# A change to a kernel

A Trainium2 kernel in raw Bass. Each change is traced through the code before it is run; then its result is given, and at the end why.

## The inputs

From the reference program:

~~~python
D_MODEL = 1024
BATCH = 1
SEQ = 4096
DEPTH = 1
HEAD_DIM = 64
SB_WIDTH = D_MODEL // 2
SB_HEADS = SB_WIDTH // HEAD_DIM
LRU_WIDTH = D_MODEL // 4
LRU_BLOCKS = LRU_WIDTH // HEAD_DIM
XA_WIDTH = D_MODEL // 4
XA_HEADS = XA_WIDTH // HEAD_DIM
D_MIX = SB_WIDTH + LRU_WIDTH + XA_WIDTH
N_MEM = 256
CONV_WIDTH = 4
LRU_C = 8.0
Q_BLOCK = 128
EPS = 1e-6
IN_SPLITS = (SB_WIDTH, SB_WIDTH, SB_WIDTH, SB_WIDTH, LRU_WIDTH, LRU_WIDTH, XA_WIDTH, XA_WIDTH)
D_IN = 4 * SB_WIDTH + 2 * LRU_WIDTH + 2 * XA_WIDTH
kernel_name = 'hymba_style_stickbreak_rglru_memxattn'
_drawn_inputs = setup_inputs
def setup_inputs(seed: int = 0) -> dict:
    key = jax.random.key(seed)
    ks = jax.random.split(key, 20)
    f32 = jnp.float32
    def gain(k, shape):
        return 1.0 + 0.02 * jax.random.normal(k, shape, f32)
    u = jax.random.uniform(ks[12], (DEPTH, LRU_WIDTH), f32, minval=0.9, maxval=0.999)
    a0 = u ** (1.0 / LRU_C)
    return {
        'x': jax.random.normal(ks[0], (BATCH, SEQ, D_MODEL), f32),
        'mem': jax.random.normal(ks[1], (BATCH, N_MEM, D_MODEL), f32),
        'norm_g': gain(ks[2], (DEPTH, D_MODEL)),
        'w_in': jax.random.normal(ks[3], (DEPTH, D_MODEL, D_IN), f32) * D_MODEL ** -0.5,
        'sb_q_g': gain(ks[4], (DEPTH, HEAD_DIM)),
        'sb_k_g': gain(ks[5], (DEPTH, HEAD_DIM)),
        'conv_w': jax.random.normal(ks[6], (DEPTH, CONV_WIDTH, LRU_WIDTH), f32) * CONV_WIDTH ** -0.5,
        'conv_b': 0.01 * jax.random.normal(ks[7], (DEPTH, LRU_WIDTH), f32),
        'w_rg': jax.random.normal(ks[8], (DEPTH, LRU_BLOCKS, HEAD_DIM, HEAD_DIM), f32) * HEAD_DIM ** -0.5,
        'b_rg': 0.01 * jax.random.normal(ks[9], (DEPTH, LRU_WIDTH), f32),
        'w_ig': jax.random.normal(ks[10], (DEPTH, LRU_BLOCKS, HEAD_DIM, HEAD_DIM), f32) * HEAD_DIM ** -0.5,
        'b_ig': 0.01 * jax.random.normal(ks[11], (DEPTH, LRU_WIDTH), f32),
        'lru_lambda': jnp.log(a0) - jnp.log1p(-a0),
        'xa_q_g': gain(ks[13], (DEPTH, HEAD_DIM)),
        'xa_k_g': gain(ks[14], (DEPTH, HEAD_DIM)),
        'mem_g': gain(ks[15], (DEPTH, D_MODEL)),
        'w_mem_kv': jax.random.normal(ks[16], (DEPTH, D_MODEL, 2 * XA_WIDTH), f32) * D_MODEL ** -0.5,
        'w_out': jax.random.normal(ks[17], (DEPTH, D_MIX, D_MODEL), f32) * D_MIX ** -0.5,
    }
def setup_inputs(seed=0):
    import zlib
    import numpy as np
    out = dict(_drawn_inputs(seed))
    spreads = {}
    factors = {'norm_g': 5.681,
     'sb_q_g': 8.0,
     'sb_k_g': 8.0,
     'conv_b': 12.635,
     'b_rg': 64.0,
     'b_ig': 64.0,
     'xa_q_g': 8.0,
     'xa_k_g': 8.0,
     'mem_g': 8.0}
    for name, (base, spread) in spreads.items():
        noise = np.random.default_rng([zlib.crc32(name.encode()), seed]).standard_normal(out[name].shape)
        drawn = base * np.exp(spread * noise) if base else spread * noise
        out[name] = __import__('jax').numpy.asarray(drawn.astype(out[name].dtype))
    for name, factor in factors.items():
        out[name] = (out[name] * factor).astype(out[name].dtype)
    return out
~~~

## The kernel

This version passes the check below. Parts that the changes do not touch are left out, as marked.

~~~python
from contextlib import ExitStack
import numpy as np
import concourse.bass as bass
from concourse import mybir
F32 = mybir.dt.float32
F16 = mybir.dt.float16
BF16 = mybir.dt.bfloat16
I32 = mybir.dt.int32
U32 = mybir.dt.uint32
ALU = mybir.AluOpType
ACT = mybir.ActivationFunctionType
AX = mybir.AxisListType
RMAX = bass.bass_isa.ReduceOp.max
P = 128
# ... lines 15 to 17 left out
WTOP = 2.0 ** 14
# ... lines 19 to 21 left out
QTOP = 2.0 ** 11
def hybrid_layer(nc, x, x_turned, mem, w_in_g, w_out_g, w_kv_v, per_partition, gain_rows, gate_blocks, out):
    S, D = x.shape[1], x.shape[2]
    NT = S // P
    KD = D // P
    GC = 512
    HD = 64
    HS = D // 2 // HD
    HX = D // 4 // HD
    NM = mem.shape[1]
    MT = NM // P
    LW = D // 4
    LH = LW // P
    TAPS = 4
    KT = 2
    ZSCALE = HD ** -0.5
    HALF = P // 2
    HW = P
    SEG = HW + 1
    HB = HS // 2
    G_Q, G_K, G_V, G_SG, G_LRU, G_XA = range(6)
    ORDER = [G_Q, G_K, G_XA, G_LRU, G_SG, G_V]
    OC = D // GC
    x_t = x[0].rearrange("(t p) d -> t p d", p=P)
    out_t = out[0].rearrange("(t p) d -> t p d", p=P)
# ... lines 47 to 54 left out
    with ctx:
# ... lines 56 to 65 left out
        wo_pair = sb("wo_pair", [P, OC, 2, KD, GC], F16)
        fail_g = sb("fail_and_take", [P, HS * SEG + HS * HW + HX * NM + 2 * GC])
        fail = fail_g[:, 0:HS * SEG].rearrange("p (h s) -> p h s", s=SEG)
        take = fail_g[:, HS * SEG:HS * SEG + HS * HW].rearrange("p (h s) -> p h s", s=HW)
        at = HS * SEG + HS * HW
# ... lines 71 to 73 left out
        xy = sb("xy", [P, D])
# ... lines 75 to 79 left out
        x_res = spare[:, KD * GC - D:KD * GC]
        y_hi = sb("y_hi", [P, KD, P], F16)
        y_lo = sb("y_lo", [P, KD, P], F16)
# ... lines 83 to 85 left out
        lx_raw = sb("lx_raw", [P, LW])
        v_sb = sb("v_sb", [P, 2, 2, GC], F16)
        k_t = sb("k_t", [P, 2, 2, HS // 2, HALF + P], F16)
        q_t = sb("q_t", [P, 2, HS // 2, P], F16)
        xq_t = sb("xq_t", [P, 2, HX // 2, P], F16)
        gate = sb("gate", [P, 2, D])
        turned = sb("turned", [P, 2, 2 * HB, P], F16)
        squares = turned[:, 0, :, :].rearrange("p c t -> p (c t)").bitcast(F32)
        mk_t = sb("mk_t", [P, 2, HX // 2, NM], F16)
        mv_pair = sb("mv_pair", [P, 2, MT, HX * HD], F16)
# ... lines 96 to 104 left out
        halves = spare[:, 0:D].bitcast(F16).rearrange("p (a c) -> p a c", a=2)
        y_halves = spare[:, D:2 * D].bitcast(F16).rearrange("p (a c) -> p a c", a=2)
        xq_halves = spare[:, 2 * D:2 * D + LW].bitcast(F16).rearrange("p (a c) -> p a c", a=2)
        rs_diag = spare[:, 2 * D + LW:2 * D + LW + P]
        h_sb = spare[:, KD * GC - D - LW:KD * GC - D].rearrange("p (h t) -> p h t", t=P)
        ident = sb("ident", [P, P])
# ... lines 111 to 116 left out
        at = 2 * KD + LH * TAPS
# ... lines 118 to 125 left out
        near_scale = few(2)
        past_scale = few(2)
# ... lines 128 to 150 left out
        carry = sb("carry", [P, 2, HS])
# ... lines 152 to 154 left out
        left = few(HS)
# ... lines 156 to 165 left out
        y_top = few(1)
        y_un = sb("y_un", [P, 2, OC])
# ... lines 168 to 185 left out
        bank = [ctx.enter_context(nc.psum_tensor(f"bank{i}", [P, GC], F32)) for i in range(8)]
        PROJ = bank[0:2]
        SCORE = bank[2:4]
        TURN = bank[4:6]
        SMALL = bank[6]
# ... lines 191 to 200 left out
        out_done = [sem(f"out_done{c}") for c in range(OC)]
        qk_turned = sem("qk_turned")
        w_turned = sem("w_turned")
        p_turned = sem("p_turned")
        y_turned = sem("y_turned")
# ... lines 206 to 208 left out
        stored = sem("stored")
        kept = {k: sem(k + "_kept") for k in ("q", "k", "v", "gate", "carry")}
        seen_made = sem("seen_made")
        masks_copied = sem("masks_copied")
# ... lines 213 to 221 left out
        zeroed = sem("zeroed")
# ... lines 223 to 246 left out
        mv_made = sem("mv_made")
        passed = sem("passed")
        alone = ("Pool", "SP")
        def have(eng, signal, tile, each=1, short=0, ahead_of_loop=False):
            if not isinstance(tile, int) or tile >= 0:
                eng.wait_ge(signal, each * (tile + 1) - short)
                if ahead_of_loop or (not isinstance(tile, int) and eng.engine.name in alone):
                    eng.sem_inc(passed, 1)
        def have_dma(eng, signal, tile):
            have(eng, signal, tile, 16)
# ... lines 257 to 264 left out
        def have_turned(eng, signal, tile):
            have(eng, signal, tile, 32)
        def stages(n):
# ... lines 268 to 273 stand in the diff
            with eng.Fori(1, NT // 2 - 1) as pair:
                body(2 * pair, 0)
# ... lines 276 to 309 left out
        def _(sp):
# ... lines 311 to 330 left out
            def keep(name, dst, src, tile, ready):
                for signal in ready:
                    have(sp, signal, tile)
# ... lines 334 to 348 stand in the diff
                if B:
                    have_dma(sp, kept["q"], n - 2)
# ... lines 351 to 356 left out
                if X and not (isinstance(n, int) and n < 0):
                    have(sp, s["y_low"], n - 2)
                    have(sp, s["x_sq"], n)
                    sp.dma_start(xy[:, :], x_t[n + 1]).then_inc(x_loaded, 16)
                    have(sp, s["x_lo_done"], n)
                    sp.dma_start(x_t32[:, :, :], x_turned[n + 1]).then_inc(xt_loaded, 16)
                if isinstance(n, int) and n == 0:
                    for c in range(4, CH):
                        load_chunk(c)
# ... lines 366 to 380 stand in the diff
                    have_dma(sp, kept["q"], n - 1)
# ... lines 382 to 397 left out
                if A:
# ... lines 399 to 402 left out
                    have(sp, s["heads"], n - 1)
                    have_dma(sp, v_back_old, n - 1)
# ... lines 405 to 414 stand in the diff
                                 (carry[:, 0, :], carry_kept[i]), (x_res, out_t[i])):
                    sp.dma_start(dst, src).then_inc(far_loaded, 16)
                with sp.Fori(0, n_steps) as j:
                    key = nc.s_assert_within(i - 1 - j, 0, NT - 2)
                    sp.dma_start(k_t[:, 0, :, :, HALF:], k_kept[key]).then_inc(far_kv, 16)
# ... lines 420 to 422 left out
                sp.dma_start(out_t[i], x_res).then_inc(far_stored, 16)
# ... lines 424 to 426 left out
        def _(pool):
# ... lines 428 to 432 left out
            def band_masks():
                pool.wait_ge(zeroed, 2)
                by_head = restart[:, :].rearrange("p (h s) -> p h s", s=SEG)
                pool.memset(by_head[:, :, HW:SEG], 1.0)
                pool.affine_select(out=by_head[:, :, HALF:HW], in_=by_head[:, :, HALF:HW], compare_op=ALU.is_gt, fill=1.0,
                                   base=0, pattern=[[0, HB], [-1, HALF]], channel_multiplier=1)
                pool.affine_select(out=seen[:, :], in_=seen[:, :], compare_op=ALU.is_gt, fill=0.0, base=0,
                                   pattern=[[-1, HALF]], channel_multiplier=1).then_inc(seen_made, 1)
            def memory_rows():
                pool.wait_ge(m_sq, MT)
                pool.tensor_scalar(rs_m[:, 0:MT], ss_m[:, 0:MT], 1.0 / D, EPS, ALU.mult, ALU.add).then_inc(m_mid, 1)
                pool.wait_ge(m_mid, 1)
                pool.tensor_tensor(rs_m[:, 0:MT], rs_m[:, 0:MT], mhalf_c[:, :].to_broadcast([P, MT]), ALU.pow
                                   ).then_inc(m_rs, 1)
            def memory_heads():
                pool.wait_ge(m_kv_sum, MT)
                pool.tensor_scalar(rs_m[:, :], ss_m[:, :], 1.0 / HD, EPS, ALU.mult, ALU.add).then_inc(m_mid, 1)
                pool.wait_ge(m_mid, 2)
                pool.tensor_tensor(rs_m[:, :], rs_m[:, :], mhalf_c[:, :].to_broadcast([P, MT * HX]), ALU.pow
                                   ).then_inc(m_rs, 1)
# ... lines 453 to 468 stand in the diff
                        pool.wait_ge(w_step, GAIN_STEPS)
                    pool.tensor_tensor(k_raw[:, :, :], k_raw[:, :, :], k_gain[:, :].unsqueeze(1).to_broadcast([P, HS, HD]),
# ... lines 471 to 473 left out
                    pool.tensor_scalar(rs[:, :], ss[:, :], 1.0 / HD, EPS, ALU.mult, ALU.add).then_inc(s["rs_mid"], 1)
# ... lines 475 to 477 left out
                if isinstance(n, int) and n == 1:
                    pool.wait_ge(w_lo, CH)
                    pool.memset(h_sb, 0.0).then_inc(zeroed, 1)
                    pool.wait_ge(zeroed, 4)
                if B:
                    have(pool, s["gates_read"], n - 1)
                    have(pool, s["conv"], n - 1, TAPS)
                    pool.tensor_tensor(in_g[:, :, :], in_g[:, :, :], xc[:, :, :], ALU.mult).then_inc(s["ui_done"], 1)
# ... lines 486 to 491 stand in the diff
                    pool.tensor_scalar(rs_x[:, :], ss_x[:, :], 1.0 / D / XTOP ** 2, EPS / XTOP ** 2, ALU.mult, ALU.add
# ... lines 493 to 495 left out
                if first:
                    memory_heads()
                    pool.wait_ge(w_sum, CH)
                    pool.memset(k_t[:, 0, :, :, 0:HALF], 0.0).then_inc(zeroed, 1)
# ... lines 500 to 506 left out
        def _(act):
            def memory_rows():
                act.wait_ge(mem_loaded, 16)
                for m in range(MT):
                    act.activation(mem_t[:, 0:D // NM, :].rearrange("p k m -> p (k m)"), mem_raw[:, m, :], ACT.Square,
                                   accum_out=ss_m[:, m:m + 1]).then_inc(m_sq, 1)
                    act.wait_ge(m_sq, m + 1)
# ... lines 514 to 534 left out
            def chunk_high(c, part=None):
# ... lines 536 to 543 left out
                for i, ks in enumerate(pieces(c)):
                    if part not in (None, i):
                        continue
                    dst = w_pair[:, ORDER[c], 0, ks, :] if c < 6 else wo_pair[:, c - 6, 0, ks, :]
                    factor = g_scaled[:, c % 2, i:i + 1] if c < 6 else g_scaled[:, c % 2, 0:1]
                    act.activation(dst, stage[STAGE[c]][:, ks, :], ACT.Copy, scale=factor).then_inc(w_hi, 1)
# ... lines 550 to 554 left out
            def body(n, p):
# ... lines 556 to 567 stand in the diff
                    last.then_inc(s["k_halo"], 1)
                if A:
# ... lines 570 to 572 left out
                    act.activation(q_raw[:, :, :], PROJ[0][:, :].rearrange("p (h d) -> p h d", d=HD), ACT.Copy,
                                   scale=unscale[:, G_Q:G_Q + 1])
                    act.activation(squares, PROJ[0][:, :], ACT.Square, scale=unscale[:, G_Q:G_Q + 1]
                                   ).then_inc(s["q_read"], 1)
# ... lines 577 to 591 stand in the diff
                    act.activation(k_raw[:, :, :], PROJ[1][:, :].rearrange("p (h d) -> p h d", d=HD), ACT.Copy,
                                   scale=unscale[:, G_K:G_K + 1])
# ... lines 594 to 602 left out
                if A:
# ... lines 604 to 607 left out
                    act.activation(xq_raw[:, :, :], PROJ[0][:, 0:HX * HD].rearrange("p (h d) -> p h d", d=HD), ACT.Copy,
                                   scale=u)
                    act.activation(squares[:, 0:HX * HD], PROJ[0][:, 0:HX * HD], ACT.Square, scale=u)
                    act.activation(gate[:, p, D - HX * HD:D], PROJ[0][:, HX * HD:GC], ACT.Sigmoid, scale=u
                                   ).then_inc(s["xa_read"], 1)
# ... lines 613 to 623 stand in the diff
                    if isinstance(n, int) and n == 1:
                        act.wait_ge(mv_made, 2)
                    for g, (dst, bias) in enumerate(((rec_g, brg), (in_g, big))):
                        for h in range(LH):
                            at = (g * LH + h) * P
                            last = act.activation(dst[:, h, :], SMALL[:, at:at + P], ACT.Sigmoid, bias=bias[:, h:h + 1])
                    last.then_inc(s["gates_read"], 1)
# ... lines 631 to 681 left out
                if B:
                    have(act, s["p_done"], n - 1)
# ... lines 684 to 689 stand in the diff
                    if not isinstance(n, int) or n:
                        have_dma(act, v_back_old, n - 2)
# ... lines 692 to 697 stand in the diff
                        have(act, proj_done[5], n)
                    act.activation(x_hi[:, :, :], x_t32[:, :, :], ACT.Copy).then_inc(s["x_hi_done"], 1)
# ... lines 700 to 735 left out
        def _(dve):
# ... lines 737 to 889 left out
            def body(n, p):
                X, A, B, C = stages(n)
                q = 1 - p
                first = isinstance(n, int) and n == 0
# ... lines 894 to 898 left out
                if first:
# ... lines 900 to 902 left out
                    chunk_factor(1)
# ... lines 904 to 921 stand in the diff
                                last = dve.tensor_scalar(xc[:, h, :], tap, cw[:, h, 0:1], cb[:, h:h + 1], ALU.mult, ALU.add)
                            else:
# ... lines 924 to 929 stand in the diff
                    have(dve, signal, n)
# ... lines 931 to 949 stand in the diff
                    if isinstance(n, int) and n < 0:
                        dve.wait_ge(ident_moved, 32)
                    dve.tensor_scalar(diagonal_of(n + 1), ident[:, :], rs_x[:, :], None, ALU.mult).then_inc(s["x_diag"], 1)
                def scale_rows():
                    have(dve, s["x_wide"], n + 1)
                    have_dma(dve, xt_loaded, n + 1)
                    dve.tensor_tensor(x_t32[:, :, :], x_t32[:, :, :],
                                      SMALL[:, 0:P].unsqueeze(1).to_broadcast([P, KD, P]), ALU.mult
                                      ).then_inc(s["x_scaled"], 1)
                def silu(signal, done, src, cols, group):
                    have(dve, signal, n)
                    dve.scalar_tensor_tensor(gate[:, p, cols], src, unscale[:, group:group + 1], gate[:, p, cols],
                                             ALU.mult, ALU.mult).then_inc(done, 1)
# ... lines 963 to 968 left out
                if A:
                    head_sums(s["k_read"], s["k_sum"], HS, HS)
# ... lines 971 to 991 stand in the diff
                    lru_rate()
                if B:
                    have(dve, s["xa_scores"], n - 1)
                    for odd in range(2):
                        last = dve.tensor_reduce(mx[:, odd::2], SCORE[odd][:, :].rearrange("p (h s) -> p h s", s=NM),
                                                 AX.X, ALU.max)
# ... lines 998 to 1003 stand in the diff
                    for raw, at, heads in ((q_raw, 0, HS), (k_raw, HS, HS), (xq_raw, 2 * HS, HX)):
# ... lines 1005 to 1018 left out
                if A:
                    silu(s["lru_read"], s["gate_l"], PROJ[1][:, LW:GC], slice(D // 2, D // 2 + LW), G_LRU)
                    have(dve, s["qk_high"], n)
                    for raw, high, low in zip((q_raw, k_raw, xq_raw), halves_of_heads(n, 0), halves_of_heads(n, 1)):
                        scale = QTOP if raw is not k_raw else gain_inv[:, 0:1]
# ... lines 1024 to 1049 left out
                if B:
# ... lines 1051 to 1055 left out
                                             ALU.mult, ALU.mult).then_inc(s["gx_done"], 1)
# ... lines 1057 to 1062 stand in the diff
                                             ALU.mult, ALU.subtract).then_inc(s["v_read"], 1)
# ... lines 1064 to 1072 left out
                if C:
                    have(dve, out_done[0], n - 2)
# ... lines 1075 to 1083 stand in the diff
                    if X:
# ... lines 1085 to 1088 left out
                    dve.tensor_tensor(xy[:, GC + LW:D], SMALL[:, 0:HX * HD], gate[:, q, GC + LW:D], ALU.mult
                                      ).then_inc(s["y_mixed"], 1)
# ... lines 1091 to 1094 left out
                if B:
# ... lines 1096 to 1105 left out
                    dve.reciprocal(y_inv[:, :], y_exp[:, :]).then_inc(s["y_steps"], 1)
# ... lines 1107 to 1117 stand in the diff
            gain_scales()
            steps(dve, body)
            dve.wait_ge(s["left_done"], NT)
            dve.tensor_reduce(left_max[:, :], left[:, :], AX.X, ALU.max).then_inc(left_top, 1)
# ... lines 1122 to 1136 left out
                    dve.tensor_scalar(near, near, new_keys[:, :], None, ALU.mult).then_inc(far["cut"], 1)
# ... lines 1138 to 1184 left out
        def _(pe):
# ... lines 1186 to 1202 left out
            def memory_product(m, part):
                pe.wait_ge(kv_loaded, 16)
                pe.wait_ge(m_evac, MT)
# ... lines 1206 to 1210 left out
            def memory_keys_turn():
                pe.wait_ge(m_kv_norm, 1)
# ... lines 1213 to 1224 stand in the diff
                static = isinstance(n, int)
                def project(c, free):
# ... lines 1227 to 1229 left out
                        pe.wait_ge(w_lo, c + 1)
# ... lines 1231 to 1236 stand in the diff
                    chunk_wide(1)
# ... lines 1238 to 1240 left out
                project(0, [(s["gate_sb"], n - 1), (s["out0_read"], n - 3)])
# ... lines 1242 to 1269 stand in the diff
                    chunk_wide(3)
# ... lines 1271 to 1274 left out
                if B:
                    have(pe, s["sig"], n - 1)
                    for c in range(HX // 2):
                        for a, b in ((0, 0), (0, 1), (1, 0)):
                            for odd in range(2):
                                r = slice(odd * HD, (odd + 1) * HD)
                                last = pe.matmul(SCORE[odd][:, c * NM:(c + 1) * NM], xq_t[r, a, c, :], mk_t[r, b, c, :],
# ... lines 1282 to 1287 stand in the diff
                        for h in range(LH):
                            at = (g * LH + h) * P
# ... lines 1290 to 1295 left out
                def spread_rows():
# ... lines 1297 to 1299 left out
                    pe.matmul(SMALL[:, 0:P], ones[:, :], diagonal_of(n + 1), start=True, stop=True).then_inc(s["x_wide"], 1)
                if static and n == 0:
                    spread_rows()
                project(4, [(s["gate_x"], n)])
# ... lines 1304 to 1311 stand in the diff
                    for h in range(HS):
                        cols = slice(h * HD, (h + 1) * HD)
                        for hi_lo, part in ((0, 0), (0, 1), (1, 0)):
                            for top, v in ((0, v_back), (HALF, v_sb)):
# ... lines 1316 to 1321 stand in the diff
                if static and n == 0:
# ... lines 1323 to 1354 stand in the diff
                with pe.Fori(0, n_steps) as j:
# ... lines 1356 to 1369 left out
                    for h in range(HS):
                        cols = slice(h * HD, (h + 1) * HD)
# ... lines 1372 to 1432 left out
~~~

## The check

Each version is built for the chip and then run in the instruction-level simulator with its race detector on. The run must end, and the outputs must be finite and agree with the reference within bounds. A version can fail by a data race, a semaphore race, a deadlock, NaN or inf, wrong values, a read of memory that it has not written, or a refusal by the build. The simulator fills memory that was never written with NaN and refuses most reads of bytes that still belong to an earlier tile.

## Change 1, to the kernel above

~~~diff
--- before.py
+++ after.py
@@ -268,6 +268,8 @@
             if not isinstance(n, int):
                 return True, True, True, True
             return tuple(0 <= n + d < NT for d in (1, 0, -1, -2))
+        def near_end(n):
+            return tuple(isinstance(n, int) and n == at for at in (NT - 1, NT, NT + 1))
         def steps(eng, body):
             for n in (-1, 0, 1):
                 body(n, n % 2)
@@ -334,15 +336,31 @@
                 sp.dma_start(dst[tile], src).then_inc(kept[name], 16)
             def turn(dst, src, signal):
                 sp.dma_start(dst, src, transpose=True).then_inc(signal, 16)
+            def store(tile):
+                have(sp, s["out_ready"], tile)
+                sp.dma_start(out_t[tile], x_res).then_inc(stored, 16)
+                have_dma(sp, stored, tile)
             def body(n, p):
                 X, A, B, C = stages(n)
+                last, after, end = near_end(n)
                 q = 1 - p
+                def weights_turned(d):
+                    have(sp, s["w_high"], n - d)
+                    have(sp, s["heads"], n - d - 1)
+                    have(sp, s["mixed"], n - d - 1)
+                    if A:
+                        have(sp, s["xq_sum"], n)
+                    turn(turned[:, 0], halves[:, 0, :], w_turned)
+                    have(sp, s["w_low"], n - d)
+                    turn(turned[:, 1], halves[:, 1, :], w_turned)
                 if C:
                     have(sp, s["y_high"], n - 2)
                     have(sp, out_done[1], n - 3)
                     turn(y_hi[:, :, :], y_halves[:, 0, :], y_turned)
                     have(sp, s["y_low"], n - 2)
                     turn(y_lo[:, :, :], y_halves[:, 1, :], y_turned)
+                    if after or end:
+                        store(n - 3)
                     if isinstance(n, int) and n == 2:
                         sp.wait_ge(w_lo, CH)
                     sp.dma_start(x_res, x_t[n - 2]).then_inc(res_loaded, 16)
@@ -366,15 +384,8 @@
                     sp.wait_ge(seen_made, 1)
                     sp.dma_start(seen[HALF:P, :], seen[0:HALF, :]).then_inc(masks_copied, 16)
                     sp.dma_start(restart[HALF:P, :], restart[0:HALF, :]).then_inc(masks_copied, 16)
-                if B:
-                    have(sp, s["w_high"], n - 1)
-                    have(sp, s["heads"], n - 2)
-                    have(sp, s["mixed"], n - 2)
-                    if A:
-                        have(sp, s["xq_sum"], n)
-                    turn(turned[:, 0], halves[:, 0, :], w_turned)
-                    have(sp, s["w_low"], n - 1)
-                    turn(turned[:, 1], halves[:, 1, :], w_turned)
+                if B and not after:
+                    weights_turned(1)
                 if A:
                     if isinstance(n, int) and n == 0:
                         sp.wait_ge(w_sum, CH)
@@ -405,10 +416,10 @@
                     have_dma(sp, v_back_new, n - 1)
                     sp.dma_start(v_back[HALF:P, p, :, :], v_sb[0:HALF, p, :, :]).then_inc(v_back_old, 16)
                     sp.dma_start(v_back[0:HALF, q, :, :], v_sb[HALF:P, p, :, :]).then_inc(v_back_new, 16)
-                if C:
-                    have(sp, s["out_ready"], n - 2)
-                    sp.dma_start(out_t[n - 2], x_res).then_inc(stored, 16)
-                    have_dma(sp, stored, n - 2)
+                if last:
+                    weights_turned(0)
+                if C and not (last or after):
+                    store(n - 2)
             steps(sp, body)
             def row(i, w, before, n_steps):
                 for dst, src in ((q_t[:, :, :, :], q_kept[i]), (gate[:, 0, 0:GC], gate_kept[i]),
@@ -453,16 +464,19 @@
             def body(n, p):
                 X, A, B, C = stages(n)
                 first = isinstance(n, int) and n == 0
-                if first:
-                    memory_rows()
-                    band_masks()
-                if B:
-                    if isinstance(n, int) and n == 1:
-                        pool.wait_ge(masks_copied, 32)
-                    have(pool, s["sig"], n - 1)
+                last, after, end = near_end(n)
+                def mask(d):
+                    have(pool, s["sig"], n - d)
                     pool.tensor_tensor(take[:, :, HALF:], take[:, :, HALF:],
                                        seen[:, :].unsqueeze(1).to_broadcast([P, HS, HALF]), ALU.mult
                                        ).then_inc(s["masked"], 1)
+                if first:
+                    memory_rows()
+                    band_masks()
+                if B and not after:
+                    if isinstance(n, int) and n == 1:
+                        pool.wait_ge(masks_copied, 32)
+                    mask(1)
                 if A:
                     have(pool, s["k_read"], n)
                     if isinstance(n, int) and n == 0:
@@ -486,6 +500,8 @@
                     have(pool, s["beta_done"], n - 1)
                     have(pool, s["ui_done"], n - 1)
                     pool.tensor_tensor(in_g[:, :, :], in_g[:, :, :], beta[:, :, :], ALU.mult).then_inc(s["u_done"], 1)
+                if last:
+                    mask(0)
                 if X:
                     have(pool, s["x_sq"], n + 1)
                     have(pool, s["x_diag"], n)
@@ -556,12 +572,25 @@
                 X, A, B, C = stages(n)
                 q = 1 - p
                 first = isinstance(n, int) and n == 0
+                last_one, after, end = near_end(n)
+                def sigmoids(d):
+                    have(act, s["scores"], n - d)
+                    for odd in range(2):
+                        z = SCORE[odd][:, :].rearrange("p (h s) -> p h s", s=HW)
+                        act.activation(fail[:, odd::2, 0:HW], z, ACT.Sigmoid, scale=past_scale[:, 0:1])
+                        last = act.activation(take[:, odd::2, :], z, ACT.Sigmoid, scale=near_scale[:, 0:1])
+                    last.then_inc(s["sig"], 1)
+                def weights_high(d):
+                    have(act, s["w"], n - d)
+                    have_turned(act, p_turned, n - d - 1)
+                    act.activation(halves[:, 0, :], take[:, :, :].rearrange("p h s -> p (h s)"), ACT.Copy, scale=WTOP
+                                   ).then_inc(s["w_high"], 1)
                 if first:
                     chunk_sum(1)
                     chunk_high(0)
                     chunk_high(1)
                     chunk_sum(2)
-                if B:
+                if B and not after:
                     have(act, qk_turned, n - 1, 96)
                     for part in range(2):
                         last = act.activation(k_t[:, p, part, :, 0:HALF], k_t[:, q, part, :, P:], ACT.Copy)
@@ -577,15 +606,10 @@
                 if first:
                     chunk_sum(3)
                     chunk_high(2)
-                if B:
+                if B and not after:
                     if isinstance(n, int) and n == 1:
                         act.wait_ge(fail_ones, 1)
-                    have(act, s["scores"], n - 1)
-                    for odd in range(2):
-                        z = SCORE[odd][:, :].rearrange("p (h s) -> p h s", s=HW)
-                        act.activation(fail[:, odd::2, 0:HW], z, ACT.Sigmoid, scale=past_scale[:, 0:1])
-                        last = act.activation(take[:, odd::2, :], z, ACT.Sigmoid, scale=near_scale[:, 0:1])
-                    last.then_inc(s["sig"], 1)
+                    sigmoids(1)
                 if A:
                     have(act, proj_done[1], n)
                     have(act, s["q_sum"], n)
@@ -613,11 +637,8 @@
                 if first:
                     chunk_sum(5)
                     chunk_high(4)
-                if B:
-                    have(act, s["w"], n - 1)
-                    have_turned(act, p_turned, n - 2)
-                    act.activation(halves[:, 0, :], take[:, :, :].rearrange("p h s -> p (h s)"), ACT.Copy, scale=WTOP
-                                   ).then_inc(s["w_high"], 1)
+                if B and not after:
+                    weights_high(1)
                 if B:
                     have(act, s["gates_done"], n - 1)
                     have(act, s["h_done"], n - 2)
@@ -684,6 +705,9 @@
                     have_turned(act, w_turned, n - 1)
                     act.activation(halves[:, 0, :], probs[:, :, :].rearrange("p h m -> p (h m)"), ACT.Copy, scale=WTOP
                                    ).then_inc(s["p_high"], 1)
+                if last_one:
+                    have(act, s["w_low"], n - 1)
+                    sigmoids(0)
                 if A:
                     have(act, proj_done[5], n)
                     have(act, s["heads"], n - 1)
@@ -692,6 +716,8 @@
                         have_dma(act, v_back_new, n - 2)
                     have_dma(act, kept["v"], n - 1)
                     act.activation(v_sb[:, p, 0, :], PROJ[1][:, :], ACT.Copy, scale=VDOWN).then_inc(s["v_hi"], 1)
+                if last_one:
+                    weights_high(0)
                 if X:
                     have(act, s["x_scaled"], n + 1)
                     if A:
@@ -904,18 +930,19 @@
                     chunk_low(1)
                     chunk_top(2)
                     chunk_rows(2)
-                if B:
-                    have(dve, s["turned_lx"], n - 1)
+                last_one, after, end = near_end(n)
+                def convolution(d):
+                    have(dve, s["turned_lx"], n - d)
                     dve.tensor_copy(conv_in[:, :, 0:TAPS - 1], conv_in[:, :, P:P + TAPS - 1]).then_inc(s["halo"], 1)
-                    have(dve, s["halo"], n - 1)
+                    have(dve, s["halo"], n - d)
                     dve.tensor_copy(conv_in[:, :, TAPS - 1:], SMALL[:, 2 * P:4 * P].rearrange("p (h t) -> p h t", t=P)
                                     ).then_inc(s["lx_evac"], 1)
-                    have(dve, s["lx_evac"], n - 1)
+                    have(dve, s["lx_evac"], n - d)
                     if isinstance(n, int) and n == 1:
                         dve.wait_ge(qk_turned, 96)
                     for j in range(TAPS):
                         if j:
-                            have(dve, s["conv"], n - 1, TAPS, TAPS - j)
+                            have(dve, s["conv"], n - d, TAPS, TAPS - j)
                         for h in range(LH):
                             tap = conv_in[:, h, j:j + P]
                             if j == 0:
@@ -924,6 +951,8 @@
                                 last = dve.scalar_tensor_tensor(xc[:, h, :], tap, cw[:, h, j:j + 1], xc[:, h, :],
                                                                 ALU.mult, ALU.add)
                         last.then_inc(s["conv"], 1)
+                if B and not after:
+                    convolution(1)
                     if isinstance(n, int) and n == 1:
                         memory_values_split()
                 def head_sums(signal, done, at, heads):
@@ -931,19 +960,39 @@
                     dve.tensor_reduce(ss[:, at:at + heads],
                                       squares[:, 0:heads * HD].rearrange("p (h d) -> p h d", d=HD), AX.X, ALU.add
                                       ).then_inc(done, 1)
-                def stick():
+                def stick(d):
                     if isinstance(n, int) and n == 1:
                         dve.wait_ge(masks_copied, 32)
-                    have(dve, s["masked"], n - 1)
+                    have(dve, s["masked"], n - d)
                     for half in range(2):
                         flat = fail_g[:, half * HB * SEG:(half + 1) * HB * SEG][:, ::-1]
                         last = dve.tensor_tensor_scan(flat, flat, restart[:, ::-1], 1.0, ALU.mult, ALU.max)
                     last.then_inc(s["scan"], 1)
-                    have(dve, s["scan"], n - 1)
-                    have_dma(dve, kept["carry"], n - 2)
-                    dve.tensor_copy(carry[:, q, :], fail[:, :, 0])
+                    have(dve, s["scan"], n - d)
+                    have_dma(dve, kept["carry"], n - d - 1)
+                    now = carry[:, (p, q)[d], :]
+                    dve.tensor_copy(now, fail[:, :, 0])
                     dve.tensor_tensor(take[:, :, :], take[:, :, :], fail[:, :, 1:SEG], ALU.mult
                                       ).then_inc(s["w"], 1)
+                    if isinstance(n, int) and n == 1:
+                        dve.memset(left[:, :], 0.0).then_inc(s["left_done"], 1)
+                    else:
+                        have(dve, s["w"], n - d)
+                        have(dve, s["left_done"], n - d - 1)
+                        dve.tensor_tensor(left[:, :], left[:, :], now, ALU.max).then_inc(s["left_done"], 1)
+                def weights_low(d):
+                    have(dve, s["w_high"], n - d)
+                    dve.scalar_tensor_tensor(halves[:, 1, :], take[:, :, :].rearrange("p h s -> p (h s)"), WTOP,
+                                             halves[:, 0, :], ALU.mult, ALU.subtract).then_inc(s["w_low"], 1)
+                def second_half(tile, parity):
+                    have(dve, out_done[1], tile)
+                    dve.scalar_tensor_tensor(x_res[:, GC:D], PROJ[1][:, :], y_un[:, parity, 1:2], x_res[:, GC:D],
+                                             ALU.mult, ALU.add).then_inc(s["out_ready"], 1)
+                def mix_low(d):
+                    have(dve, s["y_high"], n - d)
+                    have(dve, s["y_factor"], n - d)
+                    dve.scalar_tensor_tensor(y_halves[:, 1, :], xy[:, :], y_top[:, :], y_halves[:, 0, :],
+                                             ALU.mult, ALU.subtract).then_inc(s["y_low"], 1)
                 def row_diagonal():
                     have(dve, s["x_rs"], n + 1)
                     have(dve, s["x_wide"], n)
@@ -971,21 +1020,13 @@
                 if first:
                     next_chunk(3)
                     lru_start()
-                if B:
-                    stick()
-                    if isinstance(n, int) and n == 1:
-                        dve.memset(left[:, :], 0.0).then_inc(s["left_done"], 1)
-                    else:
-                        have(dve, s["w"], n - 1)
-                        have(dve, s["left_done"], n - 2)
-                        dve.tensor_tensor(left[:, :], left[:, :], carry[:, q, :], ALU.max).then_inc(s["left_done"], 1)
+                if B and not after:
+                    stick(1)
                 if A:
                     head_sums(s["xa_read"], s["xq_sum"], 2 * HS, HX)
                     silu(s["xa_read"], s["gate_x"], PROJ[0][:, HX * HD:GC], slice(D - HX * HD, D), G_XA)
-                if B:
-                    have(dve, s["w_high"], n - 1)
-                    dve.scalar_tensor_tensor(halves[:, 1, :], take[:, :, :].rearrange("p h s -> p (h s)"), WTOP,
-                                             halves[:, 0, :], ALU.mult, ALU.subtract).then_inc(s["w_low"], 1)
+                if B and not after:
+                    weights_low(1)
                 if first:
                     next_chunk(4)
                 if isinstance(n, int) and n == 1:
@@ -998,6 +1039,9 @@
                     last.then_inc(s["mx_done"], 1)
                     have(dve, s["mx_done"], n - 1)
                     dve.tensor_scalar(neg_mx[:, :], mx[:, :], past_scale[:, 1:2], None, ALU.mult).then_inc(s["neg_done"], 1)
+                if after:
+                    mix_low(2)
+                    second_half(n - 3, q)
                 if A:
                     have(dve, s["rs_done"], n)
                     have(dve, s["k_gained"], n)
@@ -1057,6 +1101,9 @@
                     have(dve, s["p_high"], n - 1)
                     dve.scalar_tensor_tensor(halves[:, 1, :], probs[:, :, :].rearrange("p h m -> p (h m)"), WTOP,
                                              halves[:, 0, :], ALU.mult, ALU.subtract).then_inc(s["p_low"], 1)
+                if last_one:
+                    convolution(0)
+                    stick(0)
                 if A:
                     have(dve, s["v_hi"], n)
                     dve.scalar_tensor_tensor(v_sb[:, p, 1, :], PROJ[1][:, :], VDOWN, v_sb[:, p, 0, :],
@@ -1075,9 +1122,10 @@
                     have_dma(dve, res_loaded, n - 2)
                     dve.scalar_tensor_tensor(x_res[:, 0:GC], PROJ[0][:, :], y_un[:, p, 0:1], x_res[:, 0:GC],
                                              ALU.mult, ALU.add).then_inc(s["out0_read"], 1)
-                    have(dve, out_done[1], n - 2)
-                    dve.scalar_tensor_tensor(x_res[:, GC:D], PROJ[1][:, :], y_un[:, p, 1:2], x_res[:, GC:D],
-                                             ALU.mult, ALU.add).then_inc(s["out_ready"], 1)
+                    if not (last_one or after):
+                        second_half(n - 2, p)
+                if last_one:
+                    weights_low(0)
                 if B:
                     have(dve, s["mixed"], n - 1)
                     have(dve, s["gx_done"], n - 1)
@@ -1107,11 +1155,10 @@
                     have(dve, s["y_steps"], n - 1, 4)
                     have(dve, s["y_high"], n - 2)
                     dve.tensor_scalar(y_top[:, :], y_inv[:, :], TOP, None, ALU.mult).then_inc(s["y_factor"], 1)
-                if B:
-                    have(dve, s["y_high"], n - 1)
-                    have(dve, s["y_factor"], n - 1)
-                    dve.scalar_tensor_tensor(y_halves[:, 1, :], xy[:, :], y_top[:, :], y_halves[:, 0, :],
-                                             ALU.mult, ALU.subtract).then_inc(s["y_low"], 1)
+                if B and not last_one:
+                    mix_low(1)
+                if after:
+                    second_half(n - 2, p)
             dve.memset(ident_rows, 0.0).then_inc(ident_rows_made, 1)
             dve.wait_ge(ident_rows_made, 1)
             dve.memset(gate[:, 1, 0:1], 1.0).then_inc(ident_rows_made, 1)
@@ -1213,12 +1260,13 @@
                 for c in range(MT * HX // 2):
                     last = pe.transpose(TURN[0][:, c * P:(c + 1) * P], mk_raw[:, c * P:(c + 1) * P], ident[:, :])
                 last.then_inc(m_turned, 1)
-            def pair_product(dst, hi, lo, pair, done):
-                for k in range(KD):
+            def pair_product(dst, hi, lo, pair, done, ks=range(KD)):
+                for k in ks:
                     pe.matmul(dst, hi[:, k, :], pair[:, 0, k, :], start=k == 0, stop=False)
                     pe.matmul(dst, hi[:, k, :], pair[:, 1, k, :], start=False, stop=False)
                     last = pe.matmul(dst, lo[:, k, :], pair[:, 0, k, :], start=False, stop=k == KD - 1)
-                last.then_inc(done, 1)
+                if k == KD - 1:
+                    last.then_inc(done, 1)
             def body(n, p):
                 X, A, B, C = stages(n)
                 q = 1 - p
@@ -1231,6 +1279,63 @@
                     for signal, tile in free:
                         have(pe, signal, tile)
                     pair_product(PROJ[c % 2][:, :], x_hi, x_lo, w_pair[:, ORDER[c]], proj_done[c])
+                last_one, after, end = near_end(n)
+                def near_scores(d):
+                    have(pe, s["lru_read"], n - d)
+                    have(pe, s["y_mixed"], n - d - 1)
+                    if d == 0:
+                        have(pe, s["gates_read"], n - 1)
+                    for c in range(LH):
+                        last = pe.transpose(SMALL[:, (2 + c) * P:(3 + c) * P], lx_raw[:, c * P:(c + 1) * P], ident[:, :])
+                    last.then_inc(s["turned_lx"], 1)
+                    if static and n == 1:
+                        pe.wait_ge(zeroed, 3)
+                    have(pe, qk_turned, n - d, 96)
+                    have(pe, s["k_halo"], n - d - 1)
+                    have(pe, s["p_done"], n - d - 1, ahead_of_loop=True)
+                    keys = k_t[:, (p, q)[d]]
+                    for c in range(HS // 2):
+                        for a, b in ((0, 0), (0, 1), (1, 0)):
+                            for top in (0, HALF):
+                                for odd in range(2):
+                                    r = slice(odd * HD, (odd + 1) * HD)
+                                    last = pe.matmul(SCORE[odd][top:top + HALF, c * HW:(c + 1) * HW],
+                                                     q_t[r, a, c, top:top + HALF], keys[r, b, c, top:top + HW],
+                                                     start=a + b == 0, stop=a == 1)
+                    last.then_inc(s["scores"], 1)
+                def out_first():
+                    have_turned(pe, y_turned, n - 2)
+                    if A:
+                        have(pe, s["gate_sb"], n)
+                    else:
+                        have(pe, s["out0_read"], n - 3)
+                    pair_product(PROJ[0][:, :], y_hi, y_lo, wo_pair[:, 0], out_done[0])
+                def out_second(ks=range(KD)):
+                    if A:
+                        have(pe, s["v_read"], n)
+                    elif 0 in ks:
+                        have(pe, s["out_ready"], n - 3)
+                    pair_product(PROJ[1][:, :], y_hi, y_lo, wo_pair[:, 1], out_done[1], ks)
+                def values_product():
+                    have_turned(pe, p_turned, n - 1)
+                    have(pe, s["gates_read"], n - 1)
+                    if static and n == 1:
+                        pe.wait_ge(mv_made, 2)
+                    if X:
+                        have(pe, s["x_scaled"], n + 1)
+                    for h in range(HX):
+                        cols = slice(h * HD, (h + 1) * HD)
+                        for m in range(MT):
+                            hi, lo = turned[:, 0, MT * h + m, :], turned[:, 1, MT * h + m, :]
+                            pe.matmul(SMALL[:, cols], hi, mv_pair[:, 0, m, cols], start=m == 0, stop=False)
+                            pe.matmul(SMALL[:, cols], hi, mv_pair[:, 1, m, cols], start=False, stop=False)
+                            pe.matmul(SMALL[:, cols], lo, mv_pair[:, 0, m, cols], start=False, stop=m == MT - 1)
+                    have(pe, s["h_done"], n - 1)
+                    if last_one:
+                        have(pe, s["lx_evac"], n)
+                    for h in range(LH):
+                        last = pe.transpose(SMALL[:, (2 + h) * P:(3 + h) * P], h_sb[:, h, :], ident[:, :])
+                    last.then_inc(s["mixed"], 1)
                 if static and n == 0:
                     memory_turn()
                     chunk_wide(0)
@@ -1242,28 +1347,10 @@
                 if static and n == 0:
                     memory_product(0, 0)
                     chunk_wide(2)
-                if B:
+                if B and not after:
                     if static and n == 1:
                         pe.wait_ge(m_evac, MT + 1)
-                    have(pe, s["lru_read"], n - 1)
-                    have(pe, s["y_mixed"], n - 2)
-                    for c in range(LH):
-                        last = pe.transpose(SMALL[:, (2 + c) * P:(3 + c) * P], lx_raw[:, c * P:(c + 1) * P], ident[:, :])
-                    last.then_inc(s["turned_lx"], 1)
-                    if static and n == 1:
-                        pe.wait_ge(zeroed, 3)
-                    have(pe, qk_turned, n - 1, 96)
-                    have(pe, s["k_halo"], n - 2)
-                    have(pe, s["p_done"], n - 2, ahead_of_loop=True)
-                    for c in range(HS // 2):
-                        for a, b in ((0, 0), (0, 1), (1, 0)):
-                            for top in (0, HALF):
-                                for odd in range(2):
-                                    r = slice(odd * HD, (odd + 1) * HD)
-                                    last = pe.matmul(SCORE[odd][top:top + HALF, c * HW:(c + 1) * HW],
-                                                     q_t[r, a, c, top:top + HALF], k_t[r, q, b, c, top:top + HW],
-                                                     start=a + b == 0, stop=a == 1)
-                    last.then_inc(s["scores"], 1)
+                    near_scores(1)
                 project(1, [(s["v_read"], n - 1), (s["out_ready"], n - 3)])
                 if static and n == 0:
                     memory_product(0, 1)
@@ -1282,6 +1369,8 @@
                                                  start=a + b == 0, stop=a == 1)
                     last.then_inc(s["xa_scores"], 1)
                     have(pe, s["conv"], n - 1, TAPS)
+                    if after:
+                        have(pe, s["y_mixed"], n - 2)
                     if static and n == 1:
                         pe.wait_ge(blocks_loaded, 16)
                     for g, by_head in enumerate((rg_blocks, ig_blocks)):
@@ -1304,8 +1393,12 @@
                 if static and n == 0:
                     chunk_wide(6)
                     values_wide()
+                if after:
+                    out_second(range(KD // 2, KD))
                 if B:
                     have_turned(pe, w_turned, n - 1)
+                    if after:
+                        have(pe, s["y_mixed"], n - 2)
                     have(pe, s["v_read"], n - 1)
                     have_dma(pe, v_back_old, n - 1)
                     have_dma(pe, v_back_new, n - 2)
@@ -1316,6 +1409,8 @@
                                 last = pe.matmul(HEADS[top:top + HALF, cols], turned[:, hi_lo, h, top:top + HALF],
                                                  v[:, q, part, cols], start=hi_lo + part == 0, stop=hi_lo == 1)
                     last.then_inc(s["heads"], 1)
+                if last_one:
+                    near_scores(0)
                 project(5, [(s["gate_l"], n)])
                 if X and not (static and n == 0):
                     spread_rows()
@@ -1323,32 +1418,13 @@
                     chunk_wide(7)
                     memory_keys_turn()
                 if C:
-                    have_turned(pe, y_turned, n - 2)
-                    if A:
-                        have(pe, s["gate_sb"], n)
-                    pair_product(PROJ[0][:, :], y_hi, y_lo, wo_pair[:, 0], out_done[0])
+                    out_first()
+                if last_one or after:
+                    values_product()
                 if C:
-                    if A:
-                        have(pe, s["v_read"], n)
-                    pair_product(PROJ[1][:, :], y_hi, y_lo, wo_pair[:, 1], out_done[1])
-                if B:
-                    have_turned(pe, p_turned, n - 1)
-                    have(pe, s["gates_read"], n - 1)
-                    if static and n == 1:
-                        pe.wait_ge(mv_made, 2)
-                    if X:
-                        have(pe, s["x_scaled"], n + 1)
-                    for h in range(HX):
-                        cols = slice(h * HD, (h + 1) * HD)
-                        for m in range(MT):
-                            hi, lo = turned[:, 0, MT * h + m, :], turned[:, 1, MT * h + m, :]
-                            pe.matmul(SMALL[:, cols], hi, mv_pair[:, 0, m, cols], start=m == 0, stop=False)
-                            pe.matmul(SMALL[:, cols], hi, mv_pair[:, 1, m, cols], start=False, stop=False)
-                            pe.matmul(SMALL[:, cols], lo, mv_pair[:, 0, m, cols], start=False, stop=m == MT - 1)
-                    have(pe, s["h_done"], n - 1)
-                    for h in range(LH):
-                        last = pe.transpose(SMALL[:, (2 + h) * P:(3 + h) * P], h_sb[:, h, :], ident[:, :])
-                    last.then_inc(s["mixed"], 1)
+                    out_second(range(KD // 2) if last_one else range(KD))
+                if B and not (last_one or after):
+                    values_product()
             steps(pe, body)
             def row(i, w, before, n_steps):
                 have(pe, far_loaded, w, 64, ahead_of_loop=True)
~~~

### Trace

1. Hunks, in order (P = 128, S = 4096, so NT = 32).
- `near_end(n)` gives flags for n = 31, 32, 33; it is false for a loop register.
- SP: `store` and `weights_turned(d)` become helpers. At n = 31 tile 31's weights are also turned, and the store of tile 29 moves to n = 32 (`x_res`, `halves`, `turned`, `w_turned`, `stored`).
- Pool: `mask(d)`, with tile 31 masked at n = 31 (`take`, `masked`).
- ACT: `sigmoids(d)` and `weights_high(d)`, also with d = 0 at n = 31. The halo copy is dropped at n = 32 (SCORE, `fail`, `take`, `halves`, `k_halo`).
- DVE: `convolution`, `stick`, `weights_low`, `second_half` and `mix_low` are parametrised and moved at 31 and 32 (`conv_in`, `xc`, `carry`, `left`, `halves`, `x_res`, `y_halves`).
- PE: `pair_product` takes `ks`. `near_scores(d)`, `out_first`, `out_second` and `values_product` are reordered at 31 and 32 (SMALL, SCORE, PROJ, HEADS).

2. Are tiles before the tail altered? For n = -1 to 30, and for the register n, all three flags are false. `near_scores(1)` has waits `n - 1 - 1 = n - 2`, as before, and `keys = k_t[:, (p, q)[1]]` is slot q. `left_done` is now incremented inside `stick`, with `now` equal to `carry[:, q, :]`, in the same order on DVE. `out_second()` has `ks=range(KD)` and increments once at k = 7. `values_product` at the end of a body matches the removed block. At n = 0 the calls are gated by B and C, as they were. The first different instruction therefore appears in body 31.

3. PE in body 31, where A, B and C hold and X does not. The printed order is:
- project(0), then near_scores(1) for tile 30
- project(1), then xa_scores(30) and the gates
- project(4), then heads(30)
- `if last_one: near_scores(0)`
- project(5), `out_first()`, `values_product()`, and `out_second(range(KD // 2))`

4. Waits inside `near_scores(0)` at n = 31:
- `have(pe, s["lru_read"], n - d)` needs 32. This comes from an ACT read of a projection. The other lines of that stage are left out, but `gate_l` uses `PROJ[1]` with the same signal before `project(5)`, so it is available.
- `have(pe, s["y_mixed"], n - d - 1)` is tile 30, that is `wait_ge(y_mixed, 31)`.
- `have(pe, s["gates_read"], n - 1)` needs 31. The gates matmuls for tile 30 precede it on PE.

5. Who makes the 31st `y_mixed`? On DVE, under `if B:`, the lines are `have(dve, s["mixed"], n - 1)`, then `gx_done`, then the product of `SMALL[:, 0:HX * HD]` and `gate[:, q, ...]` with `.then_inc(s["y_mixed"], 1)`. B first holds at n = 1, so body 1 gives 1, a middle body 16 gives 16, body 30 gives 30 and body 31 gives 31. Body 31's increment lies behind `wait_ge(mixed, 31)`.

6. Who makes the 31st `mixed`? The only printed increment is the last transpose in `values_product()`, once per body with B: body 1 gives 1, body 30 gives 30, body 31 gives 31. In body 31 the call is `if last_one or after: values_product()`, which follows `near_scores(0)`, `project(5)` and `out_first()` on the same PE queue.

7. Could the wait pass anyway? The old call in body n waited for `y_mixed` of n - 2, which body n - 1 supplies. With d = 0 the index becomes n - 1 = 30, which the same body supplies. `have` with an integer tile of 30 always emits `wait_ge(signal, 31)`; its guard skips only negative tiles. A wait on PE blocks the PE instructions behind it. The Trainium skill states that matmuls start and complete in program order and that only LDWEIGHTS is pulled ahead, so `values_product` cannot overtake. The data itself also shows the dependence: the multiply that increments `y_mixed` reads the SMALL columns that `values_product` writes. The cycle is closed: PE at `y_mixed >= 31`, DVE at `mixed >= 31`, PE's later `values_product`.

8. Could some hidden line add a spare `y_mixed`? DVE lines between are left out. One spare increment per body would make every steady wait of the passing version looser than its name says, and nothing printed suggests it. The new `if after: have(pe, s["y_mixed"], n - 2)` before the gates of body 32 asks for the same count of 31, which also reads as one increment per tile.

9. Does the DVE stop even earlier in body 31? `convolution(0)` precedes the mixing block and waits `turned_lx` for tile 31, count 32. That comes from the transposes in `near_scores(0)`, behind the blocked wait. DVE therefore halts there, ahead of `mixed`. This is a second arm of the same cycle, and leaves DVE no route to `y_mixed`.

10. Remaining places, briefly.
- Halo: `k_halo` for n - 1 = 30 needs 31, and ACT's body 31 copy gives it early. `keys` is slot p, which that copy fills in columns 0:64, and `top + HW` reaches 192 = HALF + P. This is legal.
- `p_done` for tile 30 follows xa_scores(30) on PE and is reachable.
- Split output: `out_second(range(4))` never increments. `range(4, 8)` in body 32 has start false and finishes PROJ[1] before SP's turn of y_hi, which waits `out_done[1]` of n - 3. This accumulation survives because only that bank's first matmul has start set, and A is false in body 32.
- `store(29)` in body 32 waits `out_ready` 29, which DVE's `second_half(n - 3, q)` gives. The preceding `mix_low(2)` for tile 30 feeds the `y_low` that SP awaits first, so the order agrees.
- SP's `weights_turned(0)` waits `mixed` of 30, which is also downstream of the blocked PE.

11. Could a race appear before the stop? Body 31's new work on the other engines hangs on `scores` 31 or `turned_lx` 31. `sigmoids(0)` waits `scores` count 32 and `mask(0)` waits `sig`, so none of it executes. Earlier bodies run the old order. Shapes and operands are those of the previous instructions, so no build refusal shows.

12. Weighing: the one fault is certain on every schedule. `near_scores(0)` in body 31 needs `y_mixed >= 31`, which depends on `values_product` later in the same queue. The forecast is a stop in body 31 with PE, DVE, ACT, Pool and SP waiting.

Verdict before the run: it deadlocks (chance of passing: 3 in 100).

### Result

The version deadlocked.

~~~text
DeadlockException: Deadlock detected!
simulate(): machine quiescent with 22 timeline(s) still parked — deadlock:
  core 0 I-1440: parked on SemWait { wait: SyncWait { sync_type: semaphore, id: 107, ant_name: Some("t_scores"), wait_mode: sem_ge_imm, wait_value: Some(32), wait_reg: None }, receive_overhead_ns: 8 }
  core 0 I-2563: parked on SemWait { wait: SyncWait { sync_type: semaphore, id: 100, ant_name: Some("t_turned_lx"), wait_mode: sem_ge_imm, wait_value: Some(32), wait_reg: None }, receive_overhead_ns: 7 }
[cut]
~~~

## Trying a fix

Steps 4 to 9 found it: `near_scores(0)` blocks PE at `y_mixed` 31, so `t_scores` and `t_turned_lx` never reach 32; the parked list is cut. SMALL holds tile 30's gates then, covered by `gates_read`; its last mixed rows are tile 29's, so the wait must name `n - 2`.

~~~diff
--- before.py
+++ after.py
@@ -1283,5 +1283,5 @@
                 def near_scores(d):
                     have(pe, s["lru_read"], n - d)
-                    have(pe, s["y_mixed"], n - d - 1)
+                    have(pe, s["y_mixed"], n - 2)
                     if d == 0:
                         have(pe, s["gates_read"], n - 1)
~~~

With d = 1 the count is unchanged; with d = 0 it becomes 30, already met, and tile 30's increment still follows through `values_product`. `gates_read` and `lx_evac` guard the reused SMALL columns. The risk is that `xc` or another buffer of tile 30 was guarded only through `y_mixed`: `convolution(0)` overwrites `xc` while Pool may read it, unless a left-out DVE wait, likely the recurrence's, comes first. Chance of passing: 82 in 100.

The patched version failed with a data race.

~~~text
PsumBankConflict: PSUM bank conflict (core 0): PE WRITE(bank6) and the earlier DVE READ(bank6) both use PSUM bank 6, partitions 0-31, and nothing orders them: the earlier instruction is DVE instruction #1905 and engine PE is only synchronized with DVE instructions through #1903. Two engines may not access one 2048-byte PSUM bank within the same 32-partition quadrant at the same time, reads included and whether or not their bytes overlap (here partitions 0-127 on DVE and 0-127 on PE): the bank is one single-ported RAM per partition and the hardware does not arbitrate. On trn2 the NEFF runs to completion and NRT reports TRAINIUM_NC_ERROR_TYPE_PSUM_COLLISION (NRT_EXEC_COMPLETED_WITH_ERR, code 1004), a colliding read can return corrupted data and a colliding Activation or DVE write is mostly dropped; measured for every pairing of a PE write, an Activation read or write and a DVE read or write in one block, clean across quadrants and across banks. Order the two with a semaphore wait, or put them on different banks. (neuron-cc's scheduler fences such pairs, in a pass concourse does not run
~~~

### A second try, on top of the first

The first fault is gone and another that it hid shows. SMALL is bank6. In body 31 `values_product` starts its matmuls into SMALL after `p_turned`, which orders DVE only up to tile 30's `p_low`, likely #1903. `convolution(0)` then makes the halo copy, likely #1904, and the `lx_evac` read of SMALL, likely #1905. PE waits for `lx_evac` only before the `h_sb` transposes, since it was placed by columns; but the matmuls share that bank and its quadrants. The change introduced both this early convolution and the late wait. A repair must put tile 31's `lx_evac` ahead of the first matmul, so the wait moves to the head of `values_product`. The gates of body 32 already wait for `conv` and `y_mixed`, so they need none.

~~~diff
--- before.py
+++ after.py
@@ -1318,4 +1318,6 @@
                     pair_product(PROJ[1][:, :], y_hi, y_lo, wo_pair[:, 1], out_done[1], ks)
                 def values_product():
+                    if last_one:
+                        have(pe, s["lx_evac"], n)
                     have_turned(pe, p_turned, n - 1)
                     have(pe, s["gates_read"], n - 1)
@@ -1332,6 +1334,4 @@
                             pe.matmul(SMALL[:, cols], lo, mv_pair[:, 0, m, cols], start=False, stop=m == MT - 1)
                     have(pe, s["h_done"], n - 1)
-                    if last_one:
-                        have(pe, s["lx_evac"], n)
                     for h in range(LH):
                         last = pe.transpose(SMALL[:, (2 + h) * P:(3 + h) * P], h_sb[:, h, :], ident[:, :])
~~~

All SMALL writes of `values_product` in body 31 now follow DVE's read. No cycle is added: the `lx_evac` count of 32 was already required before `mixed`, the matmuls ahead of it signal nothing, and the transposes feeding `turned_lx` are earlier on PE. What remains is a further hidden ordering fault in bodies 31 to 33, such as `xc` against Pool or a semaphore increment that a moved wait does not order. Chance of passing: 84 in 100.

The patched version passed the check.

The pass confirms that `n - 2` opens the queue and that `lx_evac` ahead of the values matmuls clears the bank conflict; it was not run on a chip. The patch cures both faults, giving up only those matmuls' overlap with DVE's copy. The first try's forecast that "`gates_read` and `lx_evac` guard the reused SMALL columns" overlooked the bank: the late wait left it open. Both tries guessed at left-out lines: a wait protecting `xc`, and the DVE numbering.

## Why change 1 failed

The rule, from the code: a wait must not need an increment that depends on a later instruction of its own queue. Before the change `near_scores` ran one body after its tile, so the `y_mixed` it needed was one body back. A chip would hang too, since the Trainium skill's page "PSUM — Partial Sum Buffer" says matmuls start and complete in program order.

The second rule is that page's too: two engines may not access one PSUM bank in the same quadrant at once, even at disjoint columns. Before the change PE reached the values matmuls after the gates, which wait for `conv` of the tile whose columns DVE had copied out; `convolution(0)` has no gates between it and `values_product()` in body 31.

The trace in hindsight. Steps 5 to 7 decided it and hold; step 9 placed DVE at `turned_lx` count 32, which the message confirms, and the `scores` wait of 32 in step 11 is there as well. Step 12's "the one fault" says too much: step 10 did not examine the late `lx_evac` wait in `values_product`, and the first try's run showed the bank conflict that it leaves. Step 4 took the availability of `lru_read` from left-out lines, and step 8 guessed that no hidden line adds a `y_mixed`; the deadlock agrees with the second. The split output and the stores in step 10 lie behind the stop; they ran to the end only in the patched version, which passed.

To carry over. When a block is called a tile earlier through an offset such as `d`, recompute every wait inside it for that call and check that the increment it needs does not depend on an instruction placed later in the same engine's queue. Then check by PSUM bank and 32-partition quadrant, not by column, what the moved block can now overlap.
